# A change to a kernel

A Trainium2 kernel in raw Bass. Each change is traced through the code before it is run; then its result is given, and at the end why.

## The inputs

From the reference program:

~~~python
D_MODEL = 1024
BATCH = 1
SEQ = 256
DEPTH = 1
DEC_BATCH = 8
DEC_SEQ = 8
PAST_LEN = 1024
PAGE_SIZE = 128
HEAD_DIM = 64
A_Q_HEADS = D_MODEL // HEAD_DIM
A_KV_HEADS = A_Q_HEADS // 4
A_GROUP = A_Q_HEADS // A_KV_HEADS
WINDOW = 128
R_HEADS = 8
R_DK = D_MODEL // (2 * R_HEADS)
R_DV = D_MODEL // R_HEADS
R_CHUNK = 128
ROPE_BASE = 10000.0
C_CHUNK = 128
C_GROUPS = 8
C_GROUP_WIDTH = D_MODEL // C_GROUPS
N_EXPERTS = 32
TOP_K = 4
D_FF = D_MODEL
SWIGLU_LIMIT = 7.0
SWIGLU_ALPHA = 1.702
MOE_BLOCK = 128
EPS = 1e-6
IN_SPLITS = (A_Q_HEADS * HEAD_DIM, A_KV_HEADS * HEAD_DIM, A_KV_HEADS * HEAD_DIM,
             R_HEADS * R_DK, R_HEADS * R_DK, R_HEADS * R_DV, R_HEADS * R_DV,
             D_MODEL, D_MODEL, 3 * D_MODEL)
kernel_name = 'hybrid_swa_retention_gmlp_moe_step'
_drawn_inputs = setup_inputs
def setup_inputs(seed: int = 0) -> dict:
    key = jax.random.key(seed)
    ks = iter(jax.random.split(key, 40))
    def nrm(shape, scale):
        return jax.random.normal(next(ks), shape, jnp.float32) * scale
    D = D_MODEL
    w_buf = min(WINDOW, PAST_LEN)
    d_in = sum(IN_SPLITS)
    return {
        'x_prompt': nrm((BATCH, SEQ, D), 1.0),
        'x_sample': nrm((DEC_BATCH, DEC_SEQ, D), 1.0),
        'c_prompt': nrm((BATCH, D), 1.0),
        'c_sample': nrm((DEC_BATCH, D), 1.0),
        'cache_attn_k': nrm((DEPTH, DEC_BATCH, w_buf, A_KV_HEADS, HEAD_DIM), 1.0),
        'cache_attn_v': nrm((DEPTH, DEC_BATCH, w_buf, A_KV_HEADS, HEAD_DIM), 1.0),
        'state_retention': nrm((DEPTH, DEC_BATCH, R_HEADS, R_DK, R_DV), 0.5),
        'ln_mix_g': 1.0 + nrm((DEPTH, D), 0.02),
        'ln_ffn_g': 1.0 + nrm((DEPTH, D), 0.02),
        'w_ada': nrm((DEPTH, D, 6 * D), 0.5 * D ** -0.5),
        'b_ada': nrm((DEPTH, 6 * D), 0.02),
        'w_in': nrm((DEPTH, D, d_in), D ** -0.5),
        'b_gate': nrm((DEPTH, 3 * D), 0.1),
        'q_norm_g': 1.0 + nrm((DEPTH, HEAD_DIM), 0.02),
        'k_norm_g': 1.0 + nrm((DEPTH, HEAD_DIM), 0.02),
        'attn_sinks': nrm((DEPTH, A_Q_HEADS), 0.5),
        'ret_norm_g': 1.0 + nrm((DEPTH, D), 0.02),
        'gm_ln_g': 1.0 + nrm((DEPTH, D), 0.02),
        'gm_ln_b': nrm((DEPTH, D), 0.02),
        'gm_ws': nrm((DEPTH, C_GROUPS, C_CHUNK, C_CHUNK), C_CHUNK ** -0.5),
        'gm_bs': 1.0 + nrm((DEPTH, C_GROUPS, C_CHUNK), 0.02),
        'w_out': nrm((DEPTH, D, D), D ** -0.5),
        'router_w': nrm((DEPTH, D, N_EXPERTS), D ** -0.5),
        'router_b': nrm((DEPTH, N_EXPERTS), 0.01),
        'moe_w1': nrm((DEPTH, N_EXPERTS, D, 2 * D_FF), D ** -0.5),
        'moe_b1': nrm((DEPTH, N_EXPERTS, 2 * D_FF), 0.01),
        'moe_w2': nrm((DEPTH, N_EXPERTS, D_FF, D), D_FF ** -0.5),
        'moe_b2': nrm((DEPTH, N_EXPERTS, D), 0.01),
    }
def setup_inputs(seed=0):
    import zlib
    import numpy as np
    out = dict(_drawn_inputs(seed))
    spreads = {}
    factors = {'cache_attn_k': 2.859,
     'ln_ffn_g': 3.441,
     'b_gate': 4.664,
     'q_norm_g': 21.714,
     'k_norm_g': 8.02,
     'attn_sinks': 200.0,
     'ret_norm_g': 7.629,
     'gm_ln_g': 24.006,
     'gm_ln_b': 24.16,
     'gm_bs': 8.0,
     'router_b': 7.165,
     'moe_b1': 8.0,
     'moe_b2': 64.0}
    for name, (base, spread) in spreads.items():
        noise = np.random.default_rng([zlib.crc32(name.encode()), seed]).standard_normal(out[name].shape)
        drawn = base * np.exp(spread * noise) if base else spread * noise
        out[name] = jnp.asarray(drawn.astype(out[name].dtype))
    for name, factor in factors.items():
        out[name] = (out[name] * factor).astype(out[name].dtype)
    return out
~~~

## The kernel

This version passes the check below. Parts that the changes do not touch are left out, as marked.

~~~python
import numpy as np
import concourse.bass as bass
from concourse import mybir
from concourse.alu_op_type import AluOpType as ALU
ACT = mybir.ActivationFunctionType
AX = mybir.AxisListType
FP32 = mybir.dt.float32
I32 = mybir.dt.int32
U32 = mybir.dt.uint32
BF16 = mybir.dt.bfloat16
P = 128
D = 1024
KD = D // P
HALF = 512
BATCH_S, STEPS = 8, 8
SEQ = 256
TOKENS = SEQ + BATCH_S * STEPS
ROWS = [P, P, TOKENS - 2 * P]
# ... lines 19 to 22 left out
NEXP, TOPK = 32, 4
LIMIT = 7.0
PAST = 1024
EPS = 1e-6
# ... lines 27 to 30 left out
ADA_UNITS, IN_UNITS, OUT_UNITS = 12, 19, 2
# ... lines 32 to 43 left out
MAX_BLOCKS = 64
# ... lines 45 to 63 left out
HALVES = ["s0", "s1", "p0", "p1"]
# ... lines 65 to 93 left out
def build(nc, ctx, ins, outs):
    def sb(name, shape, dt=FP32):
        return ctx.enter_context(nc.sbuf_tensor(name, shape, dt))
    def sem(name):
        return ctx.enter_context(nc.semaphore(name))
    ring = sb("ring", [P, SLOTS, 4096])
    xT = sb("xT", [P, KD, TOKENS])
    R = sb("R", [P, 3, D])
    T = sb("T", [P, 3, D])
    U = sb("U", [P, 3, D])
    V = sb("V", [P, 3, D])
    W = sb("W", [P, 3, D])
# ... lines 106 to 110 left out
    stat = sb("stat", [P, 96])
# ... lines 112 to 115 left out
    ps = ctx.enter_context(nc.psum_tensor("ps", [P, 8, HALF], FP32))
# ... lines 117 to 142 left out
    gains = {"s": (U[0:64, 1, :], 64), "p": (U[:, 0, :], P)}
# ... lines 144 to 179 left out
    gateT = cut(2560, 3 * P)
    y_blk = cut(2944, HALF)
# ... lines 182 to 186 left out
    b1_parts = consts[:, FIRST_CONSTS:FIRST_CONSTS + D].bitcast(BF16)
    b1_whole, b1_rest = V[:, 1, :], U[:, 2, :]
    passed = cut(4736, 2, NEXP)
    hot = cut(3456, 3, TOPK * NEXP)
    hot_gate = cut(3968, 3, TOPK * NEXP)
    top = cut(4480, 3, 8)
    top_at = cut(4512, 3, 8)
    top_gate = cut(4544, 3, TOPK)
# ... lines 195 to 200 stand in the diff
    aux_used = [sem(f"aux_used{i}") for i in range(AUX_BANKS)]
    unit_used, c_in, x_in, consts_in, params_in, mod_bias_in = map(sem, (
        "unit_used", "c_in", "x_in", "consts_in", "params_in", "mod_bias_in"))
    ln_mix_in, gm_in, gate_bias_in, ret_gain_in, ln_ffn_in, x_again_in = map(sem, (
        "ln_mix_in", "gm_in", "gate_bias_in", "ret_gain_in", "ln_ffn_in", "x_again_in"))
    router_in, b2_in, stored, kv_stored, gmlp_stored, retention_stored = map(sem, (
        "router_in", "b2_in", "stored", "kv_stored", "gmlp_stored", "retention_stored"))
    stat_clean, ga_used, gmlp_merged, scaled, merged, silu_done = map(sem, (
        "stat_clean", "ga_used", "gmlp_merged", "scaled", "merged", "silu_done"))
    squared, mean_sq, sqrt_done, select_in, tr_ready, xT_ready = map(sem, (
        "squared", "mean_sq", "sqrt_done", "select_in", "tr_ready", "xT_ready"))
    z_ready, z_used, gates_ready, diag_ready, aux_ready, dve_step = map(sem, (
        "z_ready", "z_used", "gates_ready", "diag_ready", "aux_ready", "dve_step"))
    cv_ready, mixw_ready, gate_biased, gate_ready, roped, state_ready = map(sem, (
        "cv_ready", "mixw_ready", "gate_biased", "gate_ready", "roped", "state_ready"))
    kd_ready, head_centred, head_squared, silu_scaled, new_state, state_stored = map(sem, (
        "kd_ready", "head_centred", "head_squared", "silu_scaled", "new_state", "state_stored"))
    gate2_ready, gate2_taken, y_clean, sum_clean, qk_normed, max_ready = map(sem, (
        "gate2_ready", "gate2_taken", "y_clean", "sum_clean", "qk_normed", "max_ready"))
    exp_done, probs_ready, x1_ready, top_ready, top_exp, routed = map(sem, (
        "exp_done", "probs_ready", "x1_ready", "top_ready", "top_exp", "routed"))
    table_ready, picked, gates_picked, gathered, xg_ready, g_cut_ready = map(sem, (
        "table_ready", "picked", "gates_picked", "gathered", "xg_ready", "g_cut_ready"))
    g_act_ready, act_ready, actT_done, actT_ready, gateT_done, gateT_ready = map(sem, (
        "g_act_ready", "act_ready", "actT_done", "actT_ready", "gateT_done", "gateT_ready"))
    y_ready, added, final_ready, moe_step, scattered, xg_rows = map(sem, (
        "y_ready", "added", "final_ready", "moe_step", "scattered", "xg_rows"))
    turned, b1_in, b1_split, expert_picked = map(sem, (
        "turned", "b1_in", "b1_split", "expert_picked"))
    block = ctx.enter_context(nc.Block())
    def aux_bank(name):
        return ps[:, AUX_FIRST + AUX_AT[name] % AUX_BANKS, :]
    def aux_filled(eng, name):
        eng.wait_ge(aux_ready, AUX_AT[name] + 1)
    def aux_taken(eng, name):
        n = AUX_AT[name]
        eng.wait_ge(aux_used[n % AUX_BANKS], n // AUX_BANKS + 1)
    def used(name):
        return aux_used[AUX_AT[name] % AUX_BANKS]
# ... lines 240 to 244 left out
            eng.wait_ge(aux_ready, AUX_AT[f"ada{n}"] + 1)
        else:
            eng.wait_ge(z_ready, 3 * (n + 1))
    def z_banks(idx):
# ... lines 249 to 257 stand in the diff
            if u >= DENSE_SLOTS:
                unit_consumed(sp, u - DENSE_SLOTS)
            sp.dma_start(ring[:, u % DENSE_SLOTS, :], ins["w_dense"][u, :, :]).then_inc(unit_in[u % DENSE_SLOTS], 16)
        sp.dma_start(silu_c, ins["c"]).then_inc(c_in, 16)
        load_unit(0)
        for j in range(4):
            sp.dma_start(mod_bias[32 * j:32 * j + 32], ins["b_ada"][j].partition_broadcast(32)).then_inc(mod_bias_in, 16)
        load_unit(1)
        sp.dma_start(R[:, 0:2, :], ins["x_prompt"].rearrange("(t p) d -> p t d", p=P)).then_inc(x_in, 16)
        sp.dma_start(R[0:64, 2, :], ins["x_sample"]).then_inc(x_in, 16)
        sp.dma_start(consts[:, 0:FIRST_CONSTS], ins["consts"][:, 0:FIRST_CONSTS]).then_inc(select_in, 16)
        sp.dma_start(ln_gain, ins["ln_mix_g"].partition_broadcast(P)).then_inc(ln_mix_in, 16)
# ... lines 270 to 272 left out
        sp.dma_start(consts[:, FIRST_CONSTS:], ins["consts"][:, FIRST_CONSTS:]).then_inc(consts_in, 16)
        for u in range(5, DENSE_UNITS):
            load_unit(u)
        for j in (0, 3, 4, 5, 1, 2):
            if j < DENSE_SLOTS:
                unit_consumed(sp, DENSE_UNITS - DENSE_SLOTS + j)
            elif j == DENSE_SLOTS:
                sp.wait_ge(merged, 3)
            sp.dma_start(ring[:, j, :], ins["w_moe"][0, j, :, :]).then_inc(unit_in[j], 16)
        sp.wait_ge(table_ready, 1)
        with sp.Fori(1, NEXP) as e:
            before = sp.value_load(table_i[0:1, bass.ds(MAX_BLOCKS + 1 + e, 1)], min_val=1, max_val=MAX_BLOCKS)
# ... lines 285 to 294 stand in the diff
        sp.wait_ge(state_stored, 16 * BATCH_S)
    @block.gpsimd
    def _(pool):
        aux_filled(pool, "ada0")
# ... lines 299 to 306 left out
        pool.dma_start(outs["prompt_k"], V[:, 1, 0:256]).then_inc(kv_stored, 16)
        pool.dma_start(outs["prompt_v"], V[:, 1, 256:512]).then_inc(kv_stored, 16)
        pool.dma_start(outs["sample_k"], V[0:64, 2, 0:256]).then_inc(kv_stored, 16)
        pool.dma_start(outs["sample_v"], V[0:64, 2, 256:512]).then_inc(kv_stored, 16)
        for b in range(2, BATCH_S):
            aux_filled(pool, f"pv2{b - 2}")
            load_cache(b)
        aux_filled(pool, "oback1")
# ... lines 315 to 320 left out
        def add_gate_bias(buf, half, chunk, n):
            pool.wait_ge(gate_bias_in, 16 * n)
            pool.wait_ge(z_used, 4 * (chunk + 1))
            for t, r in enumerate(ROWS):
                v = buf[0:r, t, HALF * half:HALF * half + HALF]
                nc.gpsimd.tensor_tensor(v, v, gate_bias[0:r], ALU.add).then_inc(gate_biased, 1)
# ... lines 327 to 339 left out
        pool.wait_ge(z_used, 4 * (GA1 + 1))
        for t, r in enumerate(ROWS):
            nc.gpsimd.tensor_tensor(XG[0:r, t, :], XG[0:r, t, :], gate_bias_a[0:r], ALU.add).then_inc(gate_biased, 1)
        pool.wait_ge(cv_ready, 3)
        pool.dma_start(outs["sample_gmlp_v"], XC[0:64, 2, :]).then_inc(gmlp_stored, 16)
# ... lines 345 to 350 left out
        for b in range(BATCH_S):
# ... lines 352 to 358 left out
            nc.gpsimd.tensor_scalar(kd[0:64], XQK[0:64, 2, HALF:D], const("of_batch")[0:64, b:b + 1], None, ALU.mult).then_inc(kd_ready, 1)
            if b >= 1:
                pool.wait_ge(new_state, 2 * b)
                pool.dma_start(outs["sample_retention"][b - 1].rearrange("h d e -> d h e"),
                               V[0:64, 2, :].rearrange("p (h e) -> p h e", h=RH)).then_inc(state_stored, 16)
            if b == 2:
                pool.wait_ge(z_used, 4 * (RG1 + 1))
# ... lines 366 to 374 left out
        pool.dma_start(outs["sample_retention"][BATCH_S - 1].rearrange("h d e -> d h e"),
                       V[0:64, 2, :].rearrange("p (h e) -> p h e", h=RH)).then_inc(state_stored, 16)
        pool.dma_start(outs["prompt_retention"].rearrange("h d e -> d h e"), state[0:64]).then_inc(retention_stored, 16)
        pool.dma_start(ln_ffn, ins["ln_ffn_g"].partition_broadcast(P)).then_inc(ln_ffn_in, 16)
        pool.wait_ge(gmlp_merged, 3)
        pool.dma_start(R[:, 0:2, :], ins["x_prompt"].rearrange("(t p) d -> p t d", p=P)).then_inc(x_again_in, 16)
        pool.dma_start(R[0:64, 2, :], ins["x_sample"]).then_inc(x_again_in, 16)
        pool.wait_ge(merged, 3)
        pool.dma_start(router_w, ins["router_w"]).then_inc(router_in, 16)
# ... lines 384 to 388 left out
        for half in range(2):
# ... lines 390 to 392 left out
            parts = b1_parts[:, D * half:D * half + D]
# ... lines 394 to 397 left out
            split(nc.gpsimd.tensor_tensor(b1_rest[64:96], b1_rest[64:96], parts[64:96], ALU.subtract))
            split(nc.gpsimd.tensor_copy(parts[64:96], b1_rest[64:96]))
        pool.wait_ge(retention_stored, 16)
        nc.gpsimd.memset(y_blk, 0.0).then_inc(y_clean, 1)
# ... lines 402 to 408 stand in the diff
        A = nc.scalar.activation
        def sqrt_of(cols, n, r=P):
            act.wait_ge(mean_sq, n)
            A(cols, cols, ACT.Sqrt).then_inc(sqrt_done, 1)
        def take_transposed(n, parts, first=0, last=5):
            for q in range(first, last):
                t, k0, nk = parts[q]
                act.wait_ge(tr_ready, 5 * n + q + 1)
                r = ROWS[t]
                A(xT[:, k0:k0 + nk, t * P:t * P + r], ps[:, TR_BANKS[q], :].rearrange("p (k m) -> p k m", m=r), ACT.Copy).then_inc(xT_ready, 1)
        into = {AQ0: (R, 0, ACT.Copy), AQ1: (R, HALF, ACT.Copy), AKV: (V, 0, ACT.Copy),
                CU0: (W, 0, ACT.Gelu_apprx_tanh), CU1: (W, HALF, ACT.Gelu_apprx_tanh),
                CV0: (XC, 0, ACT.Gelu_apprx_tanh), CV1: (XC, HALF, ACT.Gelu_apprx_tanh),
                RQ: (XQK, 0, ACT.Copy), RK: (XQK, HALF, ACT.Copy), RV0: (XV, 0, ACT.Copy), RV1: (XV, HALF, ACT.Copy),
                GA0: (XG, 0, ACT.Copy), GA1: (XG, HALF, ACT.Copy), GC0: (R, 0, ACT.Copy), GC1: (R, HALF, ACT.Copy),
                RG0: (XG, 0, ACT.Silu), RG1: (XG, HALF, ACT.Silu), GB0: (XC, 0, ACT.Copy), GB1: (XC, HALF, ACT.Copy),
                IN_UNITS: (W, 0, ACT.Copy), IN_UNITS + 1: (W, HALF, ACT.Copy)}
        z_pieces = iter(range(3 * (IN_UNITS + OUT_UNITS)))
        def take_pieces(count):
            for _ in range(count):
# ... lines 429 to 435 left out
                for src, tile, c, w in z_banks(idx):
                    if tile == t:
                        act.wait_ge(z_ready, n + 1)
                        A(buf[0:ROWS[t], t, c0 + c:c0 + c + w], src, func).then_inc(z_used, 1)
        def gate(buf, biased, per_tile):
            for t, r in enumerate(ROWS):
                act.wait_ge(gate_biased, biased + t + 1)
                A(buf[0:r, t, :], buf[0:r, t, :], ACT.Sigmoid).then_inc(gate_ready, 1)
        act.wait_ge(c_in, 16)
        A(silu_c, silu_c, ACT.Silu).then_inc(silu_done, 1)
        act.wait_ge(x_in, 32)
        act.wait_ge(stat_clean, 1)
        for t in (2, 0, 1):
            A(W[0:ROWS[t], t, :], R[0:ROWS[t], t, :], ACT.Square, accum_out=stat[0:ROWS[t], t:t + 1]).then_inc(squared, 1)
# ... lines 450 to 457 left out
        def take_kT(t):
            name = f"kT{t}"
            aux_filled(act, name)
            A(kTa[0:64, :, t * P:t * P + ROWS[t]], aux_bank(name)[0:64, 0:4 * ROWS[t]].rearrange("p (h m) -> p h m", h=4), ACT.Copy).then_inc(used(name), 1)
        def take_qT(t):
            n = 2 if t == 2 else 4
            for q in range(n):
# ... lines 465 to 473 left out
                A(dst, src, ACT.Copy, scale=param("q_gain")[0:64]).then_inc(used(name), 1)
        softmaxes = [0]
        def softmax(count, width):
# ... lines 477 to 480 left out
            A(stat[:, 56:56 + count], stat[:, 60:60 + count], ACT.Exp).then_inc(exp_done, 1)
        for t in range(3):
            take_kT(t)
        for t in range(2):
            take_qT(t)
            for g in range(KVH):
                softmax(4, P * (t + 1))
                take_pieces(2)
                for k in range(t + 1):
                    name = f"pT{t}{g}{k}"
                    aux_filled(act, name)
                    A(pT[:, k, :], aux_bank(name), ACT.Copy).then_inc(used(name), 1)
        take_qT(2)
        for b in range(BATCH_S):
# ... lines 495 to 499 left out
            A(pT[:, 0, 0:P], aux_bank(name)[:, 0:P], ACT.Copy).then_inc(used(name), 1)
            name = f"pv2{b}"
            aux_filled(act, name)
            A(oT[0:64, :, b * STEPS:(b + 1) * STEPS], aux_bank(name)[0:64, 0:P].rearrange("p (h t) -> p h t", h=QH), ACT.Copy).then_inc(used(name), 1)
        for h in range(2):
            name = f"oback{h}"
            aux_filled(act, name)
            A(T[0:64, 2, HALF * h:HALF * h + HALF], aux_bank(name)[0:64], ACT.Copy).then_inc(used(name), 1)
# ... lines 508 to 510 left out
        for t in range(2):
            for h in range(2):
                for src, dst in (("rqT", rqT), ("rkT", rkT)):
                    name = f"{src}{t}{h}"
                    aux_filled(act, name)
                    A(dst[0:64, 4 * h:4 * h + 4, :], aux_bank(name)[0:64].rearrange("p (h m) -> p h m", h=4), ACT.Copy).then_inc(used(name), 1)
                take_pieces(2)
                name = f"ro{t}{h}"
                aux_filled(act, name)
                A(U[:, t, HALF * h:HALF * h + HALF], aux_bank(name), ACT.Copy).then_inc(used(name), 1)
        for name, dst in (("rqT2", rqT), ("rkT2", rkT)):
            aux_filled(act, name)
            A(dst[0:64, :, 0:64], aux_bank(name)[0:64].rearrange("p (h m) -> p h m", h=8), ACT.Copy).then_inc(used(name), 1)
        take_pieces(2)
        aux_filled(act, "ro2")
        A(ro_s, aux_bank("ro2"), ACT.Copy).then_inc(used("ro2"), 1)
        gate(R, 6, 1)
        def square_heads(t):
            act.wait_ge(head_centred, t + 1)
            if t:
                act.wait_ge(mean_sq, 8 + t)
            A(squares[0:ROWS[t]], U[0:ROWS[t], t, :], ACT.Square).then_inc(head_squared, 1)
            sqrt_of(stat[:, 16:24], 9 + t)
        for b in range(BATCH_S):
            take_pieces(SAMPLE_PIECES[b])
            if b in (1, 3):
                square_heads(b // 2)
        gate(XC, 12, 1)
        for h in range(2):
            name = f"rback{h}"
# ... lines 541 to 547 stand in the diff
                name = f"g1{s}{h}"
# ... lines 549 to 561 stand in the diff
            act.wait_ge(gate2_ready, bank + 1)
            A(V[0:rows, t, HALF * (bank % 2):HALF * (bank % 2) + HALF], ps[0:rows, bank, :], ACT.Copy).then_inc(gate2_taken, 1)
        def take_gathered(i):
            act.wait_ge(gathered, i)
            A(xg_s, ps[:, 3, :], ACT.Copy).then_inc(xg_rows, 1)
        def take_turned(i):
            act.wait_ge(turned, i)
            A(xgT, ps[:, 3, :].rearrange("p (c a s) -> p c a s", c=4, a=2), ACT.Copy).then_inc(xg_ready, 1)
        take_gathered(1)
        take_turned(1)
        aux_filled(act, "gT")
        A(gateT[:, 0:TOKENS], aux_bank("gT")[:, 0:TOKENS], ACT.Copy).then_inc(used("gT"), 1)
# ... lines 574 to 577 left out
        n_blocks = act.value_load(table_i[0:1, MAX_BLOCKS:MAX_BLOCKS + 1], min_val=NEXP, max_val=MAX_BLOCKS - 1)
        with act.Fori(1, n_blocks + 1) as i:
            act.wait_ge(g_cut_ready, i)
            A(g_act, g_cut, ACT.Gelu_apprx_sigmoid).then_inc(g_act_ready, 1)
            take_gathered(i + 1)
            act.wait_ge(actT_done, i)
            A(actT, ps[:, 4, :].rearrange("p (c a s) -> p c a s", c=4, a=2), ACT.Copy).then_inc(actT_ready, 1)
            act.wait_ge(gateT_done, i)
            act.wait_ge(scattered, 3 * i)
            A(gateT[:, 0:TOKENS], ps[:, 5, 0:TOKENS], ACT.Copy).then_inc(gateT_ready, 1)
            take_turned(i + 1)
            act.wait_ge(unit_used, EXPERT_UNITS * i + 5)
            A(y_blk, ps[:, 2, :], ACT.Copy).then_inc(y_ready, 1)
    @block.vector
    def _(dve):
        X = nc.vector
        counts = {}
        def done(ins, signal=dve_step):
            counts[signal.name] = counts.get(signal.name, 0) + 1
            ins.then_inc(signal, 1)
            dve.wait_ge(signal, counts[signal.name])
        def rows(v, r, *shape):
            return v[0:r].to_broadcast([r, *shape])
        done(X.memset(stat[:, :], 1.0), stat_clean)
        def add_ada_bias(n):
# ... lines 603 to 612 stand in the diff
                    name = f"gain{n}{s}{h}"
                    cols = slice(HALF * h, HALF * h + HALF)
                    aux_filled(dve, name)
                    X.scalar_tensor_tensor(out=out[:, cols], in0=aux_bank(name)[0:r], scalar=1.0, in1=gain[0:r, cols],
# ... lines 617 to 630 stand in the diff
                    r = ROWS[t]
                    ins = X.tensor_tensor(T[0:r, t, cols], W[0:r, t, cols], aux_bank(name)[0:r], ALU.add)
                    if t == tiles[-1]:
                        ins.then_inc(used(name), 1)
                    else:
                        done(ins)
        dve.wait_ge(mod_bias_in, 64)
# ... lines 638 to 650 stand in the diff
        def head_rms(x, cols, scale, eps, n):
            r, heads, _ = x.shape
            sq = T[0:r, 1, 0:heads * HD].rearrange("p (h e) -> p h e", h=heads)
            done(X.tensor_tensor(sq, x, x, ALU.mult))
            done(X.tensor_reduce(cols[0:r], sq, AX.X, ALU.add))
            done(X.tensor_scalar(cols[0:r], cols[0:r], scale, eps, ALU.mult, ALU.add), mean_sq)
            dve.wait_ge(sqrt_done, n)
            done(X.reciprocal(cols[0:r], cols[0:r]))
            done(X.tensor_tensor(x, x, cols[0:r].unsqueeze(2).to_broadcast([r, heads, HD]), ALU.mult))
        for t, r in enumerate(ROWS):
            dve.wait_ge(z_used, 4 * AQ1 + (1, 2, 4)[t])
            head_rms(R[0:r, t, :].rearrange("p (h e) -> p h e", h=QH), stat[:, 24:40], 1.0, HD * EPS, 2 + t)
        for t, r in enumerate(ROWS):
            dve.wait_ge(z_used, 4 * AKV + (1, 2, 4)[t])
            head_rms(V[0:r, t, 0:256].rearrange("p (h e) -> p h e", h=KVH), stat[:, 40:44], 1.0 / HD, EPS, 5 + t)
            done(X.tensor_tensor(V[0:r, t, 0:256], V[0:r, t, 0:256], param("k_gain")[0:r], ALU.mult), qk_normed)
# ... lines 667 to 669 left out
        def softmax(count, width, sink, ada=None):
            softmaxes[0] += 1
            done(X.tensor_reduce(stat[:, 60:60 + count], probs[:, 0:count, 0:width], AX.X, ALU.max))
            done(X.tensor_tensor(stat[:, 60:60 + count], stat[:, 60:60 + count], sink, ALU.max))
            done(X.tensor_scalar(stat[:, 48:48 + count], stat[:, 60:60 + count], -1.0, None, ALU.mult))
# ... lines 675 to 683 left out
        for t in range(2):
            for g in range(KVH):
                if t == 0:
                    name = f"sc0{g}0"
                    aux_filled(dve, name)
                    X.tensor_tensor(probs[:, :, 0:P], aux_bank(name).rearrange("p (h k) -> p h k", h=4),
                                    window[:, P:2 * P].unsqueeze(1).to_broadcast([P, 4, P]), ALU.add).then_inc(used(name), 1)
                    aux_taken(dve, name)
                else:
                    for k in range(2):
                        name = f"sc1{g}{k}"
                        aux_filled(dve, name)
                        X.tensor_tensor(probs[:, 2 * k:2 * k + 2, :], aux_bank(name).rearrange("p (h k) -> p h k", h=2),
                                        window.unsqueeze(1).to_broadcast([P, 2, 2 * P]), ALU.add).then_inc(used(name), 1)
# ... lines 698 to 701 left out
                X.tensor_copy(T[:, t, 256 * g:256 * g + 256], aux_bank(name)[:, 0:256]).then_inc(used(name), 1)
                aux_taken(dve, name)
        for b in range(BATCH_S):
# ... lines 705 to 707 left out
            X.tensor_tensor(probs[:, 0, P:192], aux_bank(name)[:, P:192], new_mask[:, b, :], ALU.add).then_inc(used(name), 1)
            aux_taken(dve, name)
            softmax(1, 192, param("sink_rows"))
        def mix(t):
            r = ROWS[t]
            bias = param("mix_bias_s" if t == 2 else "mix_bias")
            for h in range(2):
# ... lines 715 to 717 left out
                X.tensor_tensor(tmp.rearrange("p (g c) -> p g c", g=4), aux_bank(name)[0:r].rearrange("p (g c) -> p g c", g=4),
                                bias[0:r, 4 * h:4 * h + 4].unsqueeze(2).to_broadcast([r, 4, 128]), ALU.add).then_inc(used(name), 1)
# ... lines 720 to 739 left out
        dve.wait_ge(z_used, 4 * (CV1 + 1))
# ... lines 741 to 748 left out
        dve.wait_ge(z_used, 4 * (RK + 1))
# ... lines 750 to 765 left out
        for t in range(2):
            for h in range(2):
                name = f"ra{t}{h}"
                aux_filled(dve, name)
                X.tensor_tensor(ra[:, h, :].rearrange("p (h m) -> p h m", h=4), aux_bank(name).rearrange("p (h m) -> p h m", h=4), causal4, ALU.mult).then_inc(used(name), 1)
            for h in range(2):
# ... lines 772 to 776 left out
                if t == 0:
                    X.tensor_tensor(st, src, dec, ALU.mult).then_inc(used(name), 1)
                else:
                    X.tensor_tensor(st, src, st, ALU.add).then_inc(used(name), 1)
# ... lines 781 to 783 left out
        X.tensor_tensor(ra[0:64, 0, :].rearrange("p (h m) -> p h m", h=8), aux_bank("ra2")[0:64].rearrange("p (h m) -> p h m", h=8),
                        const("blockcausal")[0:64].unsqueeze(1).to_broadcast([64, 8, 64]), ALU.mult).then_inc(used("ra2"), 1)
# ... lines 786 to 807 left out
        for b in range(BATCH_S):
# ... lines 809 to 813 left out
            X.tensor_tensor(mine, aux_bank(name)[:, 0:64].rearrange("p (h t) -> p h t", h=RH), mine, ALU.add).then_inc(used(name), 1)
            for h in range(2):
# ... lines 816 to 819 left out
                X.tensor_tensor(new, aux_bank(name)[0:64], st, ALU.add).then_inc(used(name), 1)
# ... lines 821 to 831 left out
        def merge_retention(t):
            r = ROWS[t]
            dve.wait_ge(gate_ready, 6 + t + 1)
            done(X.tensor_tensor(U[0:r, t, :], U[0:r, t, :], XC[0:r, t, :], ALU.mult))
            done(X.tensor_tensor(T[0:r, t, :], T[0:r, t, :], U[0:r, t, :], ALU.add), merged)
# ... lines 837 to 841 left out
        silu_times(2)
        merge_retention(2)
        dve.wait_ge(x_again_in, 32)
        for name in ("g1p0", "g1p1", "g1s0", "g1s1"):
# ... lines 846 to 863 stand in the diff
        def pick_slots():
            X.tensor_tensor(pick, iota.unsqueeze(1).to_broadcast([P, 3, BLOCK]), sel_now[:, 0, :].unsqueeze(2).to_broadcast([P, 3, BLOCK]), ALU.is_equal).then_inc(picked, 1)
        logits = rtmp
        done(X.memset(logits, 0.0))
        done(X.memset(slot_of, -1.0))
        done(X.memset(pick_gate, 0.0))
        done(X.memset(gateT, 0.0), added)
        for t, r in enumerate(ROWS):
            name = f"lg{t}"
            aux_filled(dve, name)
            X.tensor_tensor(logits[0:r, t, :], aux_bank(name)[0:r, 0:NEXP], param("router_b")[0:r], ALU.add).then_inc(used(name), 1)
        for t in range(3):
            aux_taken(dve, f"lg{t}")
# ... lines 877 to 889 left out
        X.tensor_copy(counted, aux_bank("cnt")[:, 0:NEXP]).then_inc(used("cnt"), 1)
# ... lines 891 to 894 left out
        done(X.tensor_tensor_scan(out=cum_of, data0=ones[:, 0:NEXP], data1=n_of, initial=0.0, op0=ALU.mult, op1=ALU.add))
# ... lines 896 to 902 left out
        for t, r in enumerate(ROWS):
# ... lines 904 to 906 left out
            X.scalar_tensor_tensor(out=s, in0=aux_bank(name)[0:r, 0:NEXP], scalar=1.0, in1=select_e[0:r, t, :], op0=ALU.add, op1=ALU.mult).then_inc(used(name), 1)
# ... lines 908 to 914 left out
        X.tensor_copy(table_i[0:1, 0:MAX_BLOCKS], table[0:1, 0, :]).then_inc(used("table"), 1)
# ... lines 916 to 935 left out
        n_blocks = dve.value_load(table_i[0:1, MAX_BLOCKS:MAX_BLOCKS + 1], min_val=NEXP, max_val=MAX_BLOCKS - 1)
        with dve.Fori(1, n_blocks + 1) as i:
# ... lines 938 to 946 left out
            X.tensor_scalar(g_cut, ps[:, 0, :], LIMIT, None, ALU.min).then_inc(g_cut_ready, 1)
            dve.wait_ge(unit_used, EXPERT_UNITS * i + 3)
            X.tensor_scalar(u_cut, ps[:, 1, :], LIMIT, -LIMIT, ALU.min, ALU.max).then_inc(dve_step, 1)
            pick_expert(e_next)
            dve.wait_ge(dve_step, i + counts["dve_step"])
            dve.wait_ge(g_act_ready, i)
            X.scalar_tensor_tensor(out=h_act, in0=u_cut, scalar=1.0, in1=g_act, op0=ALU.add, op1=ALU.mult).then_inc(act_ready, 1)
            for t, r in enumerate(ROWS):
                dve.wait_ge(scattered, 3 * i + t - 2)
# ... lines 956 to 967 stand in the diff
        mm = nc.tensor.matmul
        def tr(out, in_, r, **kw):
            return nc.tensor.transpose(out, in_, ident[0:r, 0:r], **kw)
        def aux_free(name):
# ... lines 972 to 974 left out
        def modulation(n):
# ... lines 976 to 979 left out
            for k in range(KD):
                for j in range(4):
                    last = mm(aux_bank(name)[32 * j:32 * j + 32, 0:128], silu_c[:, k, :], wv[:, k, 128 * j:128 * j + 128],
                              start=(k == 0), stop=(k == KD - 1), skip_group_check=True)
            last.then_inc(aux_ready, 1)
        def spread(n, bank, cols, r):
            for j in range(4):
                last = mm(bank[0:r, 128 * j:128 * j + 128], select[:, j, cols:cols + r], mod[:, n, :], start=True, stop=True)
            return last
        def spread_halves(kind, first, halves):
            for x in halves:
                name = f"{kind}{x}"
# ... lines 992 to 1002 stand in the diff
                ready(t, k0)
                r = ROWS[t]
                for k in range(nk):
                    tr_last = tr(ps[:, TR_BANKS[q], k * r:k * r + r], buf[0:r, t, (k0 + k) * P:(k0 + k + 1) * P], r)
                tr_last.then_inc(tr_ready, 1)
        z_pieces = iter(range(3 * (IN_UNITS + OUT_UNITS)))
        def project(count):
            for _ in range(count):
# ... lines 1011 to 1014 left out
                if t == 0:
                    unit_arrived(pe, u)
                    if idx >= 2:
                        pe.wait_ge(z_used, 4 * (idx - 1))
                if t < 2:
                    for k in range(KD):
                        last = mm(banks[t][0], xT[:, k, t * P:t * P + P], wv[:, k, :], start=(k == 0), stop=(k == KD - 1))
                else:
                    if idx >= 1:
                        pe.wait_ge(z_used, 4 * idx)
                    for k in range(KD):
                        for a in range(2):
                            last = mm(banks[2 + a][0], xT[:, k, 2 * P:TOKENS], wv[:, k, 256 * a:256 * a + 256],
                                      start=(k == 0), stop=(k == KD - 1), skip_group_check=True)
                last.then_inc(z_ready, 1)
        pe.wait_ge(silu_done, 1)
        for kind, chunks in (("gain0", (2, 3)), ("shift0", (0, 1))):
            for n in chunks:
                modulation(n)
            pe.wait_ge(select_in, 16)
# ... lines 1035 to 1041 stand in the diff
        modulation(5)
        pe.wait_ge(consts_in, 16)
        for t, r in enumerate(ROWS):
            pe.wait_ge(qk_normed, t + 1)
            name = f"kT{t}"
            aux_free(name)
            for g in range(KVH):
                last = tr(aux_bank(name)[0:64, g * r:g * r + r], V[0:r, t, g * HD:(g + 1) * HD], r)
            last.then_inc(aux_ready, 1)
        def transpose_queries(t):
            n, r = (2, 64) if t == 2 else (4, P)
            for q in range(n):
                name = f"qT{t}{q}"
                aux_free(name)
                for m in range(QH // n):
                    h = q * (QH // n) + m
                    last = tr(aux_bank(name)[0:64, m * r:m * r + r], R[0:r, t, h * HD:(h + 1) * HD], r)
# ... lines 1059 to 1197 left out
        for b in range(BATCH_S):
# ... lines 1199 to 1201 left out
            for n in range(RH):
                last = mm(aux_bank(name)[:, n * STEPS:(n + 1) * STEPS], V[0:64, b % 2, n * RDV:(n + 1) * RDV],
# ... lines 1204 to 1206 left out
            for h in range(2):
                name = f"rs2{b}{h}"
                aux_free(name)
                for n in range(4):
                    hh = 4 * h + n
                    last = mm(aux_bank(name)[0:64, n * P:n * P + P], kd[0:64, hh * RDK:(hh + 1) * RDK],
# ... lines 1213 to 1215 left out
        aux_taken(pe, f"ri{BATCH_S - 1}")
        for h in range(2):
            name = f"rback{h}"
            aux_free(name)
            for n in range(4):
# ... lines 1221 to 1246 stand in the diff
        aux_free("cnt")
        for s, r in enumerate(ROWS):
            last = mm(aux_bank("cnt")[:, 0:NEXP], ones[0:r, :], select_e[0:r, s, :], start=(s == 0), stop=(s == 2))
        last.then_inc(aux_ready, 1)
        for t, r in enumerate(ROWS):
            name = f"pos{t}"
            aux_free(name)
            for s in range(t + 1):
                w = const("before") if s == t else ones
                last = mm(aux_bank(name)[0:r, 0:NEXP], w[0:ROWS[s], 0:r], select_e[0:ROWS[s], s, :], start=(s == 0), stop=(s == t))
# ... lines 1257 to 1259 left out
        mm(aux_bank("table")[:, 0:2 * MAX_BLOCKS], ones[0:MAX_BLOCKS, :], table_rows[0:MAX_BLOCKS].rearrange("p a g -> p (a g)"),
           start=True, stop=True).then_inc(aux_ready, 1)
        def gather(n):
            pe.wait_ge(picked, n)
            for t, r in enumerate(ROWS):
                for a in range(2):
                    last = mm(ps[64 * a:64 * a + 64, 3, :], pick[0:r, t, :], T[0:r, t, HALF * a:HALF * a + HALF],
                              start=(t == 0), stop=(t == 2), skip_group_check=True)
            last.then_inc(gathered, 1)
        def turn(n):
            pe.wait_ge(xg_rows, n)
# ... lines 1271 to 1280 stand in the diff
        pe.wait_ge(gate2_taken, 4)
        gather(1)
        turn(1)
        pe.wait_ge(gates_ready, 1)
        aux_free("gT")
        for t, r in enumerate(ROWS):
# ... lines 1287 to 1292 left out
        n_blocks = pe.value_load(table_i[0:1, MAX_BLOCKS:MAX_BLOCKS + 1], min_val=NEXP, max_val=MAX_BLOCKS - 1)
        with pe.Fori(1, n_blocks + 1) as i:
# ... lines 1295 to 1297 left out
            for half in range(2):
                for j in (2 * half, 2 * half + 1):
                    pe.wait_ge(unit_in[j], 16 * e + 16 * (filled(j) + 1))
                    wv = ring[:, j, :].rearrange("p (k c) -> p k c", k=4)
                    for k in range(4):
                        for a in range(2):
                            last = mm(ps[64 * a:64 * a + 64, half, :], xgT[:, k, j % 2, :], wv[:, k, HALF * a:HALF * a + HALF],
# ... lines 1305 to 1313 left out
            scatter(i, 0)
            gather(i + 1)
            pe.wait_ge(act_ready, i)
            for c in range(4):
                last = tr(ps[:, 4, c * P:(c + 1) * P], h_act[:, c * P:(c + 1) * P], P)
            last.then_inc(actT_done, 1)
            pe.wait_ge(gates_picked, i)
            for t, r in enumerate(ROWS):
                last = tr(ps[:, 5, t * P:t * P + r], pick_gate[0:r, t, :, :], r)
            last.then_inc(gateT_done, 1)
            scatter(i, 1)
            pe.wait_ge(actT_ready, i)
            for j in (4, 5):
                pe.wait_ge(unit_in[j], 16 * e + 16 * (filled(j) + 1))
                wv = ring[:, j, :].rearrange("p (k c) -> p k c", k=4)
                for k in range(4):
                    for a in range(2):
                        last = mm(ps[64 * a:64 * a + 64, 2, :], actT[:, k, j - 4, :], wv[:, k, HALF * a:HALF * a + HALF],
                                  start=(j == 4 and k == 0), stop=(j == 5 and k == 3), skip_group_check=True)
                last.then_inc(unit_used, 1)
                if j == 4:
                    turn(i + 1)
                    scatter(i, 2)
# ... lines 1337 to 1343 stand in the diff
    c["ident"][:] = np.eye(P)
    c["causal"][:] = p[:, None] <= p[None, :]
    q = np.arange(64)
    c["blockcausal"][:64] = (q[:, None] // STEPS == q[None, :] // STEPS) & (q[:, None] <= q[None, :])
# ... lines 1348 to 1415 left out
OUT_SHAPES = {
# ... lines 1417 to 1420 left out
def kernel(**inputs):
# ... lines 1422 to 1426 left out
    outs = {name: nc.dram_tensor("out_" + name, shape, FP32, kind="ExternalOutput").ap() for name, shape in OUT_SHAPES.items()}
# ... lines 1428 to 1436 left out
~~~

## The check

Each version is built for the chip and then run in the instruction-level simulator with its race detector on. The run must end, and the outputs must be finite and agree with the reference within bounds. A version can fail by a data race, a semaphore race, a deadlock, NaN or inf, wrong values, a read of memory that it has not written, or a refusal by the build. The simulator fills memory that was never written with NaN and refuses most reads of bytes that still belong to an earlier tile.

## Change 1, to the kernel above

~~~diff
--- before.py
+++ after.py
@@ -195,6 +195,7 @@
     top_sum = cut(4560, 3)
     table_rows = cut(4608, 2, MAX_BLOCKS)
     xg_s = W[:, 2, 0:HALF]
+    h_ready, summed = sem("h_ready"), sem("summed")
     unit_in = [sem(f"unit_in{s}") for s in range(SLOTS)]
     state_in = [sem(f"state_in{i}") for i in range(2)]
     cache_in = [sem(f"cache_in{i}") for i in range(2)]
@@ -249,9 +250,10 @@
         s = idx % 2
         return [(ps[:, s, :], 0, 0, HALF), (ps[:, 2 + s, :], 1, 0, HALF),
                 (ps[0:64, 4, 0:256], 2, 0, 256), (ps[64:128, 4, 0:256], 2, 256, 256)]
+    FINAL_BANKS = [6, 0, 2]
     TR_BANKS = [4, 0, 1, 3, 2]
     TR_NORM = [(2, 0, 8), (0, 0, 4), (1, 0, 4), (0, 4, 4), (1, 4, 4)]
-    TR_MERGED = [(0, 0, 4), (0, 4, 4), (1, 0, 4), (1, 4, 4), (2, 0, 8)]
+    TR_LATER = [(0, 0, 4), (0, 4, 4), (1, 0, 4), (1, 4, 4), (2, 0, 8)]
     @block.sync
     def _(sp):
         def load_unit(u):
@@ -285,10 +287,12 @@
             for j in range(EXPERT_UNITS):
                 sp.wait_ge(unit_used, EXPERT_UNITS * before + j)
                 sp.dma_start(ring[:, j, :], ins["w_moe"][bass.ds(e, 1), j, :, :].rearrange("a p n -> p (a n)")).then_inc(unit_in[j], 16)
+        for t in range(2):
+            sp.wait_ge(final_ready, t + 1)
+            sp.dma_start(outs["y_prompt"][t * P:(t + 1) * P, :], R[:, t, :]).then_inc(stored, 16)
         sp.wait_ge(final_ready, 3)
-        sp.dma_start(outs["y_prompt"].rearrange("(t p) d -> p t d", p=P), R[:, 0:2, :]).then_inc(stored, 16)
         sp.dma_start(outs["y_sample"], R[0:64, 2, :]).then_inc(stored, 16)
-        sp.wait_ge(stored, 32)
+        sp.wait_ge(stored, 48)
         sp.wait_ge(kv_stored, 64)
         sp.wait_ge(gmlp_stored, 16)
         sp.wait_ge(retention_stored, 16)
@@ -402,7 +406,7 @@
         pool.wait_ge(y_clean, 1)
         for a in range(2):
             pool.dma_start(y_blk[64 * a:64 * a + NEXP], ins["b2"][:, HALF * a:HALF * a + HALF]).then_inc(b2_in, 16)
-        aux_taken(pool, "shift1p1")
+        pool.wait_ge(h_ready, 3)
         nc.gpsimd.memset(U[:, :, :], 0.0).then_inc(sum_clean, 1)
     @block.scalar
     def _(act):
@@ -541,7 +545,7 @@
             aux_filled(act, name)
             A(U[0:64, 2, HALF * h:HALF * h + HALF], aux_bank(name)[0:64], ACT.Copy).then_inc(used(name), 1)
         square_heads(2)
-        take_transposed(1, TR_MERGED, 0, 4)
+        take_transposed(1, TR_LATER, 0, 4)
         act.wait_ge(state_stored, 16 * BATCH_S)
         for s, rows, t in (("p", P, 0), ("s", 64, 2)):
             for h in range(2):
@@ -549,13 +553,22 @@
                 aux_filled(act, name)
                 A(V[0:rows, t, HALF * h:HALF * h + HALF], aux_bank(name)[0:rows], ACT.Copy).then_inc(used(name), 1)
         take_pieces(2)
-        take_transposed(1, TR_MERGED, 4)
-        for t, pieces in enumerate((3, 1, 0)):
+        take_transposed(1, TR_LATER, 4)
+        for x in HALVES:
+            name = f"shift1{x}"
+            aux_filled(act, name)
+            cols = slice(HALF * int(x[1]), HALF * int(x[1]) + HALF)
+            if x[0] == "s":
+                A(T[0:64, 2, cols], aux_bank(name)[0:64], ACT.Copy).then_inc(used(name), 1)
+            else:
+                A(T[:, 0, cols], aux_bank(name), ACT.Copy)
+                A(T[:, 1, cols], aux_bank(name), ACT.Copy).then_inc(used(name), 1)
+        for t, pieces in enumerate((2, 1, 1)):
             take_pieces(pieces)
             act.wait_ge(x1_ready, t + 1)
             A(W[0:ROWS[t], t, :], R[0:ROWS[t], t, :], ACT.Square, accum_out=stat[0:ROWS[t], t:t + 1]).then_inc(squared, 1)
-        sqrt_of(stat[:, 0:3], 12)
-        take_transposed(2, TR_NORM)
+            sqrt_of(stat[:, t:t + 1], 12 + t)
+        take_transposed(2, TR_LATER)
         act.wait_ge(top_ready, 1)
         A(top_gate, top_gate, ACT.Exp).then_inc(top_exp, 1)
         for bank, (rows, t) in enumerate(((P, 0), (P, 0), (64, 2), (64, 2))):
@@ -603,10 +616,11 @@
             name = f"ada{n}"
             aux_filled(dve, name)
             X.tensor_tensor(mod[:, n, :], aux_bank(name)[:, 0:128], mod_bias[:, n // 4, 128 * (n % 4):128 * (n % 4) + 128], ALU.add).then_inc(used(name), 1)
-        def root_mean_square(n):
-            done(X.tensor_scalar(stat[:, 0:3], stat[:, 0:3], 1.0 / D, EPS, ALU.mult, ALU.add), mean_sq)
+        def root_mean_square(tiles, n):
+            mean, root = stat[:, tiles], stat[:, 4 + tiles.start:4 + tiles.stop]
+            done(X.tensor_scalar(mean, mean, 1.0 / D, EPS, ALU.mult, ALU.add), mean_sq)
             dve.wait_ge(sqrt_done, n)
-            done(X.reciprocal(stat[:, 4:7], stat[:, 0:3]))
+            done(X.reciprocal(root, mean))
         def scale_gain(gain, n):
             for s, (out, r) in gains.items():
                 for h in range(2):
@@ -617,14 +631,13 @@
                                            op0=ALU.add, op1=ALU.mult).then_inc(used(name), 1)
             for x in HALVES:
                 aux_taken(dve, f"gain{n}{x}")
-        def normalise():
-            for t in (2, 0, 1):
-                r = ROWS[t]
-                done(X.scalar_tensor_tensor(out=W[0:r, t, :], in0=R[0:r, t, :], scalar=stat[0:r, 4 + t:5 + t],
-                                            in1=gains["s" if t == 2 else "p"][0][0:r], op0=ALU.mult, op1=ALU.mult))
-        def shift(n):
+        def normalise(t):
+            r = ROWS[t]
+            done(X.scalar_tensor_tensor(out=W[0:r, t, :], in0=R[0:r, t, :], scalar=stat[0:r, 4 + t:5 + t],
+                                        in1=gains["s" if t == 2 else "p"][0][0:r], op0=ALU.mult, op1=ALU.mult))
+        def shift():
             for x, tiles in (("s0", (2,)), ("s1", (2,)), ("p0", (0, 1)), ("p1", (0, 1))):
-                name = f"shift{n}{x}"
+                name = f"shift0{x}"
                 cols = slice(HALF * int(x[1]), HALF * int(x[1]) + HALF)
                 aux_filled(dve, name)
                 for t in tiles:
@@ -638,13 +651,14 @@
         add_ada_bias(2)
         add_ada_bias(3)
         dve.wait_ge(squared, 3)
-        root_mean_square(1)
+        root_mean_square(slice(0, 3), 1)
         dve.wait_ge(ln_mix_in, 16)
         scale_gain(ln_gain, 0)
-        normalise()
+        for t in (2, 0, 1):
+            normalise(t)
         add_ada_bias(0)
         add_ada_bias(1)
-        shift(0)
+        shift()
         for x in HALVES:
             aux_taken(dve, f"shift0{x}")
         dve.wait_ge(params_in, 16)
@@ -846,18 +860,22 @@
             aux_taken(dve, name)
         dve.wait_ge(ln_ffn_in, 16)
         scale_gain(ln_ffn, 1)
-        for h in range(2):
-            cols = slice(HALF * h, HALF * h + HALF)
-            for t, r in enumerate(ROWS):
-                dve.wait_ge(z_used, 4 * (IN_UNITS + h) + (1, 2, 4)[t])
-                done(X.tensor_tensor(W[0:r, t, cols], W[0:r, t, cols], V[0:r, 2 if t == 2 else 0, cols], ALU.mult))
-                done(X.tensor_tensor(R[0:r, t, cols], R[0:r, t, cols], W[0:r, t, cols], ALU.add), x1_ready if h else dve_step)
-        dve.wait_ge(squared, 6)
-        root_mean_square(12)
-        normalise()
-        shift(1)
         for x in HALVES:
             aux_taken(dve, f"shift1{x}")
+        def residual(t, h):
+            r = ROWS[t]
+            cols = slice(HALF * h, HALF * h + HALF)
+            dve.wait_ge(z_used, 4 * (IN_UNITS + h) + (1, 2, 4)[t])
+            done(X.tensor_tensor(W[0:r, t, cols], W[0:r, t, cols], V[0:r, 2 if t == 2 else 0, cols], ALU.mult))
+            done(X.tensor_tensor(R[0:r, t, cols], R[0:r, t, cols], W[0:r, t, cols], ALU.add), x1_ready if h else dve_step)
+        for t in range(3):
+            residual(t, 0)
+        for t, r in enumerate(ROWS):
+            residual(t, 1)
+            dve.wait_ge(squared, 3 + t + 1)
+            root_mean_square(slice(t, t + 1), 12 + t)
+            normalise(t)
+            done(X.tensor_tensor(T[0:r, t, :], W[0:r, t, :], T[0:r, t, :], ALU.add), h_ready)
         dve.wait_ge(retention_stored, 16)
         dve.wait_ge(params_in, 16)
         iota = const("iota")
@@ -956,12 +974,17 @@
                 both = U[0:r, t, :].rearrange("p (a b) -> p a b", a=2)
                 X.tensor_tensor(both, ps[0:r, 6:8, :], both, ALU.add).then_inc(added, 1)
         for t, r in enumerate(ROWS):
-            dve.wait_ge(scattered, 3 * n_blocks + t + 1)
-            both = U[0:r, t, :].rearrange("p (a b) -> p a b", a=2)
-            X.tensor_tensor(both, ps[0:r, 6:8, :], both, ALU.add).then_inc(added, 1)
-            dve.wait_ge(added, 3 * n_blocks + t + 2)
+            dve.wait_ge(added, 3 * n_blocks + t - 1)
             X.tensor_tensor(U[0:r, t, :], U[0:r, t, :], V[0:r, 2 if t == 2 else 0, :], ALU.mult).then_inc(scaled, 1)
             dve.wait_ge(scaled, t + 1)
+            X.tensor_tensor(R[0:r, t, :], R[0:r, t, :], U[0:r, t, :], ALU.add).then_inc(summed, 1)
+            dve.wait_ge(summed, t + 1)
+        for t, r in enumerate(ROWS):
+            dve.wait_ge(scattered, 3 * n_blocks + t + 1)
+            first = FINAL_BANKS[t]
+            X.tensor_tensor(U[0:r, t, :].rearrange("p (a b) -> p a b", a=2), ps[0:r, first:first + 2, :],
+                            V[0:r, 2 if t == 2 else 0, :].rearrange("p (a b) -> p a b", a=2), ALU.mult).then_inc(scaled, 1)
+            dve.wait_ge(scaled, 3 + t + 1)
             X.tensor_tensor(R[0:r, t, :], R[0:r, t, :], U[0:r, t, :], ALU.add).then_inc(final_ready, 1)
     @block.tensor
     def _(pe):
@@ -992,11 +1015,9 @@
                 aux_free(name)
                 cols, r = (P, 64) if x[0] == "s" else (0, P)
                 spread(first + int(x[1]), aux_bank(name), cols, r).then_inc(aux_ready, 1)
-        def shifted(n):
-            def ready(t, k0):
-                for x in (("s0", "s1") if t == 2 else (f"p{k0 // 4}",)):
-                    aux_taken(pe, f"shift{n}{x}")
-            return ready
+        def shifted(t, k0):
+            for x in (("s0", "s1") if t == 2 else (f"p{k0 // 4}",)):
+                aux_taken(pe, f"shift0{x}")
         def transpose_all(buf, parts, ready, n, first=0, last=5):
             for q in range(first, last):
                 t, k0, nk = parts[q]
@@ -1035,7 +1056,7 @@
             for n in chunks:
                 aux_taken(pe, f"ada{n}")
             spread_halves(kind, chunks[0], HALVES)
-        transpose_all(T, TR_NORM, shifted(0), 0)
+        transpose_all(T, TR_NORM, shifted, 0)
         pe.wait_ge(xT_ready, 5)
         project(9)
         modulation(4)
@@ -1221,26 +1242,34 @@
                 hh = 4 * h + n
                 last = tr(aux_bank(name)[0:64, n * P:n * P + P], ro_s[:, hh * 64:hh * 64 + 64], P)
             last.then_inc(aux_ready, 1)
-        merged_tile = lambda t, k0: pe.wait_ge(merged, t + 1)
-        transpose_all(T, TR_MERGED, merged_tile, 1, 0, 4)
+        def is_merged(t, k0):
+            pe.wait_ge(merged, t + 1)
+        transpose_all(T, TR_LATER, is_merged, 1, 0, 4)
         spread_halves("g1", 4, ("p0", "p1", "s0", "s1"))
         pe.wait_ge(xT_ready, 9)
         project(2)
-        transpose_all(T, TR_MERGED, merged_tile, 1, 4)
+        transpose_all(T, TR_LATER, is_merged, 1, 4)
         spread_halves("gain1", 8, HALVES)
-        spread_halves("shift1", 6, HALVES[0:3])
+        spread_halves("shift1", 6, HALVES)
         pe.wait_ge(xT_ready, 10)
         project(4)
-        spread_halves("shift1", 6, HALVES[3:])
-        transpose_all(T, TR_NORM, shifted(1), 2)
-        pe.wait_ge(xT_ready, 15)
-        pe.wait_ge(router_in, 16)
-        for t, r in enumerate(ROWS):
-            name = f"lg{t}"
+        pe.wait_ge(z_used, 4 * (IN_UNITS + 2))
+        def is_normed(t, k0):
+            pe.wait_ge(h_ready, t + 1)
+        def router_logits(t):
+            r, name = ROWS[t], f"lg{t}"
             aux_free(name)
             for k in range(KD):
                 last = mm(aux_bank(name)[0:r, 0:NEXP], xT[:, k, t * P:t * P + r], router_w[:, k, :], start=(k == 0), stop=(k == KD - 1))
             last.then_inc(aux_ready, 1)
+        transpose_all(T, TR_LATER, is_normed, 2, 0, 4)
+        pe.wait_ge(router_in, 16)
+        for t in range(2):
+            pe.wait_ge(xT_ready, 10 + 2 * (t + 1))
+            router_logits(t)
+        transpose_all(T, TR_LATER, is_normed, 2, 4)
+        pe.wait_ge(xT_ready, 15)
+        router_logits(2)
         for bank, (cols, r) in enumerate(((0, P), (0, P), (P, 64), (P, 64))):
             spread(10 + bank % 2, ps[:, bank, :], cols, r).then_inc(gate2_ready, 1)
         pe.wait_ge(routed, 1)
@@ -1271,10 +1300,10 @@
             for c in range(4):
                 last = tr(ps[:, 3, c * P:(c + 1) * P], xg_s[:, c * P:(c + 1) * P], P)
             last.then_inc(turned, 1)
-        def scatter(n, t):
+        def scatter(n, t, first=6):
             pe.wait_ge(added, 3 * n + t - 2)
             for a in range(2):
-                last = mm(ps[:, 6 + a, :], gateT[64 * a:64 * a + 64, t * P:(t + 1) * P], y_blk[64 * a:64 * a + 64, :], start=True, stop=True)
+                last = mm(ps[:, first + a, :], gateT[64 * a:64 * a + 64, t * P:(t + 1) * P], y_blk[64 * a:64 * a + 64, :], start=True, stop=True)
             last.then_inc(scattered, 1)
         def filled(j):
             return DENSE_UNITS // DENSE_SLOTS if j < DENSE_SLOTS else 0
@@ -1337,7 +1366,7 @@
         pe.wait_ge(y_ready, n_blocks + 1)
         pe.wait_ge(gateT_ready, n_blocks + 1)
         for t in range(3):
-            scatter(n_blocks + 1, t)
+            scatter(n_blocks + 1, t, FINAL_BANKS[t])
 def shape_constants():
     c = {name: np.zeros((P, width), np.float32) for name, width in CONST_WIDTHS}
     p = np.arange(P)
~~~

### Trace

**Step 1. The hunks in order.**
- Two new semaphores, `h_ready` and `summed`.
- `FINAL_BANKS = [6, 0, 2]`; `TR_MERGED` becomes `TR_LATER`.
- SP stores `y_prompt` per tile from `R`; `stored` goes to 48.
- Pool waits on `h_ready` 3 before it clears `U`.
- ACT renames the transposes, copies `shift1*` banks into `T`, takes pieces 2, 1, 1, does a square root per tile, then `take_transposed(2, TR_LATER)`.
- DVE `root_mean_square`, `normalise` and `shift` are reshaped; the initial use is adapted.
- DVE residual, norm and shift addition run per tile and signal `h_ready`.
- DVE tail: `U*V` and `R+U` for the running sum, then PSUM times `V` and a second `R+U`. The tail no longer increments `added`.
- PE: `shifted` is simplified, all `shift1` spreads go before `project(4)`, there is a wait on `z_used`, and router logits are per tile.
- PE `scatter` gains `first`; the final scatters use `FINAL_BANKS`.

**Step 2. Stores.** `final_ready` is incremented once per tile. SP waits 1, 2, 3 and issues three stores of 16, so 48 is reachable and equals the sum.

**Step 3. The shift copies into `T`.** Could ACT overwrite `T` while PE still transposes the merged rows? `take_transposed(1, TR_LATER, 4)` waits for `tr_ready` 5·1+4+1 = 10, which is the last merged transpose. The copies follow it. For the `p` halves, `A(T[:, 0, cols], ...)` has no increment and only the second copy signals `used(name)`. ScalarE is a strict FIFO by the Trainium skill's PSUM page, though issue order alone is not completion. The code already reads completions in order on this engine: `z_used` values `(1, 2, 4)[t]` tell successive ACT instructions apart. A small doubt stays about the first copy, at most.

**Step 4. Can the earlier spread of `shift1` block?** The value of `AUX_BANKS` is not printed. With three banks, `shift1p1` needs `shift1s0` taken. ACT takes it after `tr_ready` 10 and two output pieces, both issued by PE earlier (`project(2)` and `transpose_all(..., 1, 4)`). DVE drains the gains after the `g1` banks. No cycle is found here.

**Step 5. Pieces and residual.** The output units have idx 19 and 20. ACT takes 2, then 2: out0 t0, t1, t2 and out1 t0, giving `z_used` 76+4+1 = 81. DVE `residual(0,1)` waits for 4·20+1 = 81. The next pieces give 82 and 84, and DVE waits for 82 and 84. PE's third piece of idx 20 waits for `z_used` 80, met in ACT's first trip. The totals 2+2+1+1 = 6 cover all output pieces.

**Step 6. Root mean square.** `squared` stands at 3 and then goes 4, 5, 6; DVE waits `3 + t + 1`. `mean_sq` reached 11 through the head norms (`sqrt_of(stat[:, 16:24], 9 + t)`), so 12, 13, 14 match `sqrt_of(..., 12 + t)` and `dve.wait_ge(sqrt_done, n)`. Rows 64 to 127 of `stat[:, 2]` are not written by tile 2's accumulation, but the memset to 1.0 and later positive scalings keep them finite.

**Step 7. `h_ready`, `U` and the `T` sum.** DVE waits on all `shift1` `used` counts, then writes `T = W + T` three times, each with `done(..., h_ready)`. The gains in `U` are last read by `normalise(2)`, before `h_ready` 3, so Pool's memset is ordered after them.

**Step 8. Transposes and logits.** PE waits for `z_used` 4·21 = 84, so banks 0 to 4 are drained before `TR_BANKS` are written. ACT reaches 84 in its third trip, needing `x1_ready` 2 and `mean_sq` 13, both from DVE without PE's help. Logits of tile 0 wait for `xT_ready` 12, tile 1 for 14, tile 2 for 15, matching the piece order (0,0), (0,4), (1,0), (1,4), (2,·).

**Step 9. The tail: what does `added` reach?** Let N be the value of `n_blocks`.
- `done(X.memset(gateT, 0.0), added)` gives 1.
- Each trip of DVE's `Fori(1, n_blocks + 1)` does three `X.tensor_tensor(both, ps[0:r, 6:8, :], both, ALU.add).then_inc(added, 1)`. Trip 1 ends at 4, trip 2 at 7, trip N at 3N+1.
- The old tail confirms the base: after its first own increment it waited for `3 * n_blocks + t + 2` = 3N+2 at t = 0.
- The new tail waits for `3 * n_blocks + t - 1`, that is 3N-1, 3N, 3N+1, all reachable from the loop. Its instructions increment `scaled`, `summed` and `final_ready`, never `added`.

The final value of `added` is therefore 3N+1.

**Step 10. What do the final scatters need?** Is the wait in `scatter` relaxed for the new banks? The hunk changes only the signature and the matmul's destination. `pe.wait_ge(added, 3 * n + t - 2)` stays, and the call is `scatter(n_blocks + 1, t, FINAL_BANKS[t])`.
- t = 0: 3(N+1)+0-2 = 3N+1. Met.
- t = 1: 3N+3+1-2 = 3N+2. It was met before by the tail's first `added` increment, which is removed.
- t = 2: 3N+3. Also unreachable.

For N = 32 the count stops at 97 and PE waits for 98. In the main loop the same formula is sound: trip i, t = 1 waits for 3i-1, and DVE's add for tile 0 of that trip reaches it.

**Step 11. What follows the stalled wait.** PE issues scatter t = 0 into banks 6 and 7, so `scattered` reaches 3N+1 and DVE finishes tile 0 with `final_ready` 1. DVE then waits for `scattered` 3N+2, which only PE's stalled scatter would give. SP stores tile 0 and waits for `final_ready` 2. Pool and ACT give no printed increment to `added`, and the old tail's arithmetic leaves no room for a hidden one.

**Step 12. Remaining tail places.** The product with PSUM as in0 and `V` as in1 has one PSUM input, which VectorE may take. Its 4-byte SBUF output is legal. `scaled` counts 1 to 3 and then 4 to 6, matching `3 + t + 1`. The product with PSUM is not reached for t = 1 and 2.

**Step 13. Weighing.** The only firm fault is the unmet `added` wait in the second final scatter. It does not depend on timing and holds for every N. The uncounted first ACT copy in step 3 is a remote possibility. The forecast is a hang at the end of the kernel: PE waits for `added` 3N+2, DVE for `scattered` 3N+2 and SP for `final_ready` 2.

Verdict before the run: it deadlocks (chance of passing: 3 in 100).

### Result

The version deadlocked.

~~~text
DeadlockException: Deadlock detected!
simulate(): machine quiescent with 23 timeline(s) still parked — deadlock:
  The program has branches, so an instruction said to be still to come may never run.
  Core 0: PE is stuck at I-4548 (Matmult, kernel.py:1306): added (Sem188) is 103 and must be >= 104. Everything found on this core that adds to it has run; DVE I-2068 (TensorTensor, kernel.py:975) is the last in program order.
  Core 0: DVE is stuck at I-2101 (TensorTensor, kernel.py:985): scattered (Sem191) is 103 and must be >= 104. PE I-4549 (Matmult, kernel.py:1306) would add 1, but comes 1 instruction after I-4548, where PE is stuck; 1 more instruction would add to it.
  Core 0: SP is stuck at I-209 (DMACopy, kernel.py:292): final_ready (Sem189) is 1 and must be >= 2. DVE I-2103 (TensorTensor, kernel.py:98
~~~

## Why change 1 failed

Another version passed the same check. Against the failing version:

~~~diff
--- before.py
+++ after.py
@@ -973,8 +973,8 @@
                 dve.wait_ge(scattered, 3 * i + t - 2)
                 both = U[0:r, t, :].rearrange("p (a b) -> p a b", a=2)
                 X.tensor_tensor(both, ps[0:r, 6:8, :], both, ALU.add).then_inc(added, 1)
+        dve.wait_ge(added, 3 * n_blocks + 1)
         for t, r in enumerate(ROWS):
-            dve.wait_ge(added, 3 * n_blocks + t - 1)
             X.tensor_tensor(U[0:r, t, :], U[0:r, t, :], V[0:r, 2 if t == 2 else 0, :], ALU.mult).then_inc(scaled, 1)
             dve.wait_ge(scaled, t + 1)
             X.tensor_tensor(R[0:r, t, :], R[0:r, t, :], U[0:r, t, :], ALU.add).then_inc(summed, 1)
@@ -1300,11 +1300,13 @@
             for c in range(4):
                 last = tr(ps[:, 3, c * P:(c + 1) * P], xg_s[:, c * P:(c + 1) * P], P)
             last.then_inc(turned, 1)
-        def scatter(n, t, first=6):
-            pe.wait_ge(added, 3 * n + t - 2)
+        def scatter_tile(t, first):
             for a in range(2):
                 last = mm(ps[:, first + a, :], gateT[64 * a:64 * a + 64, t * P:(t + 1) * P], y_blk[64 * a:64 * a + 64, :], start=True, stop=True)
             last.then_inc(scattered, 1)
+        def scatter(n, t):
+            pe.wait_ge(added, 3 * n + t - 2)
+            scatter_tile(t, 6)
         def filled(j):
             return DENSE_UNITS // DENSE_SLOTS if j < DENSE_SLOTS else 0
         pe.wait_ge(gate2_taken, 4)
@@ -1365,8 +1367,9 @@
                     scatter(i, 2)
         pe.wait_ge(y_ready, n_blocks + 1)
         pe.wait_ge(gateT_ready, n_blocks + 1)
+        pe.wait_ge(added, 3 * n_blocks + 1)
         for t in range(3):
-            scatter(n_blocks + 1, t, FINAL_BANKS[t])
+            scatter_tile(t, FINAL_BANKS[t])
 def shape_constants():
     c = {name: np.zeros((P, width), np.float32) for name, width in CONST_WIDTHS}
     p = np.arange(P)
~~~

The message reports PE stuck on `added`, which is 103 and must be >= 104. The memset of `gateT` gives `added` its first increment. Each DVE loop trip then adds three, so after N trips it is 3N+1. A value of 103 means N = 34.

The changed DVE tail signals only `scaled`, `summed` and `final_ready`. `scatter`, however, still holds `pe.wait_ge(added, 3 * n + t - 2)` and is called with n = `n_blocks + 1`. Tile 0 needs 3·35-2 = 103, which is met. Tile 1 needs 104 and tile 2 would need 105.

The removed tail used to make 104 after reading tile 0's banks. PE therefore never issues tile 1. DVE waits for `scattered` 104 with only 103 present, and SP waits for `final_ready` 2.

The repair moves the matmuls and the `scattered` increment into `scatter_tile`, which has no wait, and keeps the wait in the loop's `scatter`. The final scatters run behind one `pe.wait_ge(added, 3 * n_blocks + 1)`, a value the loop reaches. This cures the hang and still orders the last reads of banks 6 and 7 before they are rewritten; tiles 1 and 2 go to banks 0 to 3.

The deciding rule comes from the code's own counts: a wait above a semaphore's final value never ends. The Trainium skill's hang page lists unsatisfiable semaphore waits as a hang cause, so a chip would hang too (not run).

The trace in hindsight. The forecast was right. Step 10 decided it, with step 9's final count of 3N+1. The message confirms both with N = 34: `added` 103 against 104. Step 11's chain matches: DVE waits for `scattered` 104, SP for `final_ready` 2. The trace's N = 32 was only an example.



Step 3's doubt about the first `A(T[:, 0, cols], ...)` copy, which has no increment, is not settled for a chip by the deadlock. The passing version keeps those lines and the race detector accepted them, which settles nothing about a chip. Step 4 rested on an assumed three banks, since `AUX_BANKS` is not printed. Step 12's chains for banks 0, 1 and 3 lean partly on left-out lines; the passing version uses the same banks.

To carry over. When a change removes the instructions that increment a semaphore, recompute its final value and compare it with every remaining wait on it, including waits inside helper functions called with the last index.
